# A change to a kernel

A Trainium2 kernel in raw Bass. Each change is traced through the code before it is run; then its result is given, and at the end why.

## The inputs

From the reference program:

~~~python
D_MODEL = 1024
BATCH = 1
SEQ = 256
DEPTH = 2
RET_HEADS = 4
RET_DK = 256
RET_DV = 512
RET_CHUNK = 128
ROPE_BASE = 10000.0
GN_EPS = 1e-5
NSA_HEADS = 16
NSA_KV_GROUPS = 2
NSA_HD = 64
CMP_LEN = 32
CMP_STRIDE = 16
CMP_HIDDEN = 256
SEL_BLOCK = 64
SEL_TOPK = 8
WINDOW = 512
NSA_Q_BLOCK = 64
FORCED_SCORE = 1e4
REL_BUCKETS = 32
REL_MAX_DIST = 128
FFN_HIDDEN = -(-8 * D_MODEL // (3 * 256)) * 256
EPS = 1e-6
NEG_INF = -1e30
SPLIT_SIZES = (RET_HEADS * RET_DK, RET_HEADS * RET_DK, RET_HEADS * RET_DV, RET_HEADS * RET_DV,
               NSA_HEADS * NSA_HD, 6 * NSA_KV_GROUPS * NSA_HD, 3 * NSA_HEADS, D_MODEL, D_MODEL)
C_IN = sum(SPLIT_SIZES)
CHUNK = 64
Q_BLOCK = 128
HEAD_DIM = 64
A_HEADS = 4
B_HEADS = 8
C_HEADS = 8
IDX_HEADS = 4
IDX_DIM = 64
TOPK_MAX = 256
N_BRANCHES = 3
D_FF = 4 * D_MODEL
PLE_DIM = 256
ROPE_THETA = 10000.0
A_QK = A_HEADS * 2 * HEAD_DIM
A_V = A_HEADS * 2 * HEAD_DIM
A_WIDTH = A_V
B_WIDTH = B_HEADS * HEAD_DIM
C_WIDTH = C_HEADS * HEAD_DIM
def setup_inputs(seed=0):
    out = dict(first_inputs(seed))
    for name, value in second_inputs(seed + 1).items():
        if name != "x":
            out[name + "_2"] = value
    return out
def setup_inputs(seed=0):
    import zlib
    import numpy as np
    out = dict(_drawn_inputs(seed))
    spreads = {}
    factors = {'norm_mix_g': 3.096,
     'cmp_pos_k': 8.0,
     'cmp_pos_v': 4.785,
     'norm_ffn_g': 3.227,
     'norm_final_g': 3.292,
     'a_q_norm_2': 2.772,
     'a_k_norm_2': 3.012,
     'a_lambda_2': 2.74,
     'c_q_norm_2': 8.0,
     'c_k_norm_2': 8.0,
     'idx_k_norm_2': 3.05,
     'ple_norm_2': 6.29}
    for name, (base, spread) in spreads.items():
        noise = np.random.default_rng([zlib.crc32(name.encode()), seed]).standard_normal(out[name].shape)
        drawn = base * np.exp(spread * noise) if base else spread * noise
        out[name] = __import__('jax').numpy.asarray(drawn.astype(out[name].dtype))
    for name, factor in factors.items():
        out[name] = (out[name] * factor).astype(out[name].dtype)
    return out
~~~

## The kernel

This version passes the check below. Parts that the changes do not touch are left out, as marked.

~~~python
from contextlib import ExitStack
import math
import numpy as np
# ... lines 4 to 9 stand in the diff
AX = mybir.AxisListType.X
P = 128
T = 256
D = 1024
KD = D // P
LAYERS = 2
# ... lines 16 to 21 stand in the diff
NC = (T - 32) // 16 + 1
FF = 2816
KF = FF // P
ACCS = 3
class Plan:
    def __init__(self, banks, ring):
        self.banks, self.ring, self.names, self.tiles, self.count, self.before = banks, ring, [], {}, 0, {}
    def add(self, name, tiles=0):
        self.before[name] = len(self.names)
        self.names.append(name)
        self.tiles[name] = list(range(self.count, self.count + tiles))
        self.count += tiles
    def n(self, name):
        return self.before[name]
    def bank(self, name):
        return self.before[name] % self.banks
    def units_of_bank(self, b):
# ... lines 39 to 44 stand in the diff
    for h in range(RH):
        p.add(f"qr{h}", 1)
# ... lines 47 to 76 left out
    for u in range(4):
        p.add(f"wo{u}", 1)
    p.add("norm2")
    for u in range(FF // W):
        p.add(f"fa{u}", 1)
# ... lines 82 to 88 stand in the diff
    0, 128, 256, 384, 512, 1024, 1536, 3072, 3073, 3074, 3075
C1 = 3083
def first_block(nc, outer, ring, x, x_in, w1, m1, c1, onehot, onehot_rev, flip_in, rel):
    plan = first_plan()
    UNITS = len(plan.names)
    with ExitStack() as ctx:
        def sb(name, shape):
# ... lines 96 to 122 stand in the diff
        work = sb("work", [P, 2 * 800 + 2 * 1024])
# ... lines 124 to 129 stand in the diff
        th = thb[:, 0:4, :].rearrange("p (b c) t -> p b (c t)", b=2)
        rstd = sb("rstd", [P, 2, T])
# ... lines 132 to 141 left out
        lga = ctx.enter_context(nc.psum_tensor("lga", [P, 512], F32))
        lgb = ctx.enter_context(nc.psum_tensor("lgb", [P, 512], F32))
# ... lines 144 to 154 left out
        loaded = [sem(f"tile_loaded{s}") for s in range(RING)]
        misc_in, con_in, x_in_s = sem("misc_loaded"), sem("con_loaded"), sem("x_loaded")
        row_out, bias_in, flipped, bias_set = sem("row_stored"), sem("bias_loaded"), sem("flipped"), sem("bias_set")
        tab_set, row_made, row_copied, cb_made, cb_copied = (sem(n) for n in (
            "tab_set", "row_made", "row_copied", "cb_made", "cb_copied"))
        unit_done = sem("unit_done")
        bank_read = [sem(f"bank_read{b}") for b in range(ACCS)]
        squares, h_ready, x_final = sem("squares"), sem("h_ready"), sem("x_final")
        rstd_ready, final_root = sem("rstd_ready"), sem("final_root")
        rot_added, wins_ready, gates_set = sem("rot_added"), sem("wins_ready"), sem("gates_set")
# ... lines 165 to 176 stand in the diff
            b = plan.bank(name)
            eng.wait_ge(bank_read[b], L * plan.units_of_bank(b) + plan.n(name) // ACCS + 1)
        block = ctx.enter_context(nc.Block())
        @block.sync
        def _(sp):
            sp.dma_start(x[:], x_in).then_inc(x_in_s, 16)
            sp.dma_start(con[:], c1).then_inc(con_in, 16)
            sp.dma_start(tab[0:32, :], rel).then_inc(con_in, 16)
            sp.dma_start(oh, onehot).then_inc(con_in, 16)
            sp.dma_start(ohr, onehot_rev).then_inc(con_in, 16)
            sp.dma_start(flip, flip_in).then_inc(con_in, 16)
            for L in range(LAYERS):
                if L:
                    sp.wait_ge(h_ready, L * 16)
                sp.dma_start(misc[:], m1[L]).then_inc(misc_in, 16)
                for name in plan.names:
# ... lines 193 to 204 stand in the diff
                            sp.wait_ge(row_copied, 1)
                            sp.dma_start(row_dram[:, :], rowb).then_inc(row_out, 16)
                            sp.wait_ge(row_out, 16)
                            sp.dma_start(biasr.rearrange("p (h n) -> p h n", h=NH),
# ... lines 209 to 211 left out
        def _(pe):
            mm = nc.tensor.matmul
            def begin(L, name):
                b, n = plan.bank(name), plan.n(name)
                before = L * plan.units_of_bank(b) + n // ACCS
                if before:
                    pe.wait_ge(bank_read[b], before)
                return acc[b]
            def tile(L, t):
                s = t % RING
                pe.wait_ge(loaded[s], 16 * (L * plan.tiles_of_slot(s) + t // RING + 1))
                return ring[:, s]
            def features(L, name, src, chunks=KD):
                ps = begin(L, name)
                ws = [tile(L, t) for t in plan.tiles[name]]
                for j in range(2):
                    for k in range(chunks):
# ... lines 229 to 234 stand in the diff
                for j in range(2):
                    for k in range(KD):
                        last = mm(ps[:, j, :], src[:, k, j * P:(j + 1) * P], w[:, k, :],
                                  start=(k == 0), stop=(k == KD - 1))
                last.then_inc(unit_done, 1)
            def norm(L, name, base):
                ps = begin(L, name)
                for k in range(KD):
                    if k % 2 == 0:
                        pe.wait_ge(squares, base + k // 2 + 1)
                    last = mm(ps[:, 0, :], m_one, sq[:, k, :], start=(k == 0), stop=(k == KD - 1))
                last.then_inc(unit_done, 1)
# ... lines 247 to 254 left out
            for L in range(LAYERS):
# ... lines 256 to 394 left out
                features(L, "wn3", on)
                var(3)
# ... lines 397 to 413 stand in the diff
                last = mm(acc[0][:, 0, :], m_one, sq[:, k, :], start=(k == 0), stop=(k == KD - 1))
            last.then_inc(unit_done, 1)
        @block.scalar
        def _(act):
            op = nc.scalar.activation
            def squares_of():
                for p in range(4):
                    yield p
                    op(sq[:, 2 * p:2 * p + 2, :], x[:, 2 * p:2 * p + 2, :], ACT.Square).then_inc(squares, 1)
# ... lines 423 to 427 left out
            for qt in range(2):
                src = (lga, lgb)[qt][:, 0:NC * NH].rearrange("p (n h) -> p h n", n=NC)
# ... lines 430 to 433 left out
            for L in range(LAYERS):
# ... lines 435 to 507 left out
                take_heads(3)
                square_devs(2)
# ... lines 510 to 523 stand in the diff
            op(rstd[:, 0, :], acc[0][:, 0, :], ACT.Sqrt, bias=con[:, C_EPS:C_EPS + 1]).then_inc(final_root, 1)
        @block.vector
        def _(dve):
            v = nc.vector
            links = [0]
            def linked(ins):
# ... lines 530 to 536 stand in the diff
                    v.scalar_tensor_tensor(out=h[:, k, :], in0=x[:, k, :], scalar=misc[:, gain + k:gain + k + 1],
                                           in1=rstd[:, 0, :], op0=ALU.mult, op1=ALU.mult).then_inc(h_ready, 1)
# ... lines 539 to 545 stand in the diff
                    if n >= 2:
                        dve.wait_ge(rot_added, L * 8 + n - 1)
# ... lines 548 to 563 left out
                first = gates[:, 0, :].rearrange("p (h b) -> p h b", b=3)[:, :, 0]
# ... lines 565 to 623 left out
                def take_nsa(u):
                    done(dve, L, f"wn{u}")
                    v.scalar_tensor_tensor(out=mix[:, 2 * u:2 * u + 2, :], in0=thb[:, 2 * u:2 * u + 2, :], scalar=1.0,
                                           in1=unit(f"wn{u}")[:], op0=ALU.add, op1=ALU.mult) \
                        .then_inc(read(f"wn{u}"), 1)
                for u in range(RH):
# ... lines 630 to 635 stand in the diff
                        dve.wait_ge(mix_ready, L * 4 + u - 1)
                    v.scalar_tensor_tensor(out=part[:, u % 2, :].rearrange("p (a t) -> p a t", a=2),
# ... lines 638 to 656 stand in the diff
            dve.wait_ge(final_root, 1)
            linked(v.reciprocal(rstd[:, 0, :], rstd[:, 0, :]))
# ... lines 659 to 664 left out
        def _(pool):
            g_ = nc.gpsimd
# ... lines 667 to 672 left out
            for L in range(LAYERS):
# ... lines 674 to 697 left out
                for u in range(RH):
# ... lines 699 to 701 left out
                    g_.tensor_tensor(G[:, 4 * u:4 * u + 4, :], G[:, 4 * u:4 * u + 4, :], dev[:, u % 2], ALU.mult) \
                        .then_inc(y_ready, 1)
                for u in range(4):
                    taken(pool, L, f"wr{u}")
# ... lines 706 to 711 stand in the diff
def weight_tiles(w):
    k, n = w.shape
    out = []
    for u in range(n // W):
# ... lines 716 to 778 left out
HID = 4 * D
KH = HID // P
TOP = 64
ACCS2 = 4
GONE = -3e38
QK_ITEMS = ("ik", "iq", "ck0", "ck1", "cq0", "cq1", "ak0", "ak1", "aq0", "aq1")
def second_plan():
# ... lines 786 to 823 left out
    for u in range(4):
        p.add(f"dn{u}", 4)
    p.add("norm3")
    for u in range(4):
        p.add(f"pg{u}", 1)
# ... lines 829 to 835 stand in the diff
E_ID, E_ONE, E_G1, E_G64, E_HEAD, E_ROT, E_TRI, E_NEG, E_CH, E_S01, E_SNEG, E_FREQ, E_EPS, E_EPS64 = \
# ... lines 837 to 842 left out
def second_block(nc, outer, ring, x, w2, m2, c2, pos, pt, out):
    plan = second_plan()
    UNITS = len(plan.names)
    with ExitStack() as ctx:
        def sb(name, shape, dt=F32):
            return ctx.enter_context(nc.sbuf_tensor("b_" + name, shape, dt))
        def sem(name):
# ... lines 850 to 882 stand in the diff
        sinb = sb("sinb", [P, T])
        posi = sb("posi", [P, T], I32)
        ang = mrg[:, 0, :]
        turn = mrg[:, 1:3, :]
# ... lines 887 to 900 left out
        loaded = [sem(f"tile_loaded{s}") for s in range(RING)]
        misc_in, con_in, p_in, out_stored = sem("misc_loaded"), sem("con_loaded"), sem("p_loaded"), sem("out_stored")
        unit_done = sem("unit_done")
        bank_read = [sem(f"bank_read{b}") for b in range(ACCS2)]
        angles, rope_set = sem("angles"), sem("rope_set")
        squares, h_ready, x_ple = sem("squares"), sem("h_ready"), sem("x_ple")
        qk_rstd, qk_out = sem("qk_rstd"), sem("qk_out")
        idx_done, rel_ready, chosen_ready, lam_exp = sem("idx_done"), sem("rel_ready"), sem("chosen"), sem("lam_exp")
        lam_in, lam_set = sem("lam_in"), sem("lam_set")
        z_done, ln_ready, z_read, sp_ready, zs_done, e_ready, a_ready, bo_done, yb_ready = (sem(n) for n in (
            "z_done", "ln_ready", "z_read", "sp_ready", "zs_done", "e_ready", "a_ready", "bo_done", "yb_ready"))
        c_lg, c_read, c_max, c_exp, c_coef, c_prob, c_tr, c_pt, c_av, yc_ready = (sem("c_" + n) for n in (
            "logits", "read", "max", "exp", "coef", "prob", "transposed", "probT", "values", "y"))
        a_lg, a_read, a_max, a_exp, a_coef, a_prob, a_tr, a_pt, a_av, a_raw, a_rstd, ya_ready = (
# ... lines 915 to 932 stand in the diff
            sp.dma_start(con[:], c2).then_inc(con_in, 16)
            sp.dma_start(posi[:], pos).then_inc(con_in, 16)
            for L in range(LAYERS):
# ... lines 936 to 944 stand in the diff
                            sp.wait_ge(h_ready, L * 24)
                            sp.wait_ge(x_ple, L * 4)
                        sp.dma_start(misc[:], m2[L]).then_inc(misc_in, 16)
                        sp.dma_start(pin[:], pt[L]).then_inc(p_in, 16)
            sp.wait_ge(x_ple, LAYERS * 4)
            sp.dma_start(out, x[:]).then_inc(out_stored, 16)
            sp.wait_ge(out_stored, 16)
        @block.tensor
        def _(pe):
            mm = nc.tensor.matmul
            def begin(L, name):
                b, n = plan.bank(name), plan.n(name)
                before = L * plan.units_of_bank(b) + n // ACCS2
                if before:
                    pe.wait_ge(bank_read[b], before)
                return acc[b]
            def tile(L, t):
                s = t % RING
                pe.wait_ge(loaded[s], 16 * (L * plan.tiles_of_slot(s) + t // RING + 1))
                return ring[:, s]
            def features(L, name, src, chunks=KD):
                ps = begin(L, name)
                ws = [tile(L, t) for t in plan.tiles[name]]
                for j in range(2):
                    for k in range(chunks):
# ... lines 970 to 975 stand in the diff
                for j in range(2):
                    for k in range(chunks):
                        last = mm(ps[:, j, :], w[:, k, at + j * P:at + (j + 1) * P], src[:, k, :],
                                  start=(k == 0), stop=(k == chunks - 1))
                last.then_inc(unit_done, 1)
# ... lines 981 to 988 left out
            def norm(L, name, base):
                ps = begin(L, name)
                for k in range(KD):
                    if k % 2 == 0:
                        pe.wait_ge(squares, base + k // 2 + 1)
                    last = mm(ps[:, 0, :], cmat(E_ONE), sq[:, k, :], start=(k == 0), stop=(k == KD - 1))
                last.then_inc(unit_done, 1)
# ... lines 996 to 1015 left out
            for L in range(LAYERS):
# ... lines 1017 to 1119 left out
                for n in range(AH + 2):
# ... lines 1121 to 1138 left out
                    if n >= 2:
                        m = n - 2
                        ps = begin(L, f"msa{m}")
                        pe.wait_ge(a_raw, L * AH + m + 1)
                        mm(ps[:, 0, :], cmat(E_HEAD), sqa[:, m % 2, :], start=True, stop=True).then_inc(unit_done, 1)
# ... lines 1144 to 1164 stand in the diff
        @block.scalar
        def _(act):
# ... lines 1167 to 1172 left out
            def squares_of():
                for p in range(4):
                    yield p
                    op(sq[:, 2 * p:2 * p + 2, :], x[:, 2 * p:2 * p + 2, :], ACT.Square).then_inc(squares, 1)
# ... lines 1177 to 1204 left out
            for L in range(LAYERS):
# ... lines 1206 to 1279 left out
                for n in range(AH + 2):
# ... lines 1281 to 1289 left out
                    if 1 <= n <= AH:
                        m, b = n - 1, (n - 1) % 2
                        act.wait_ge(a_tr, L * AH + n)
                        op(probT[:, b, :], tr[:, 0:384], ACT.Copy).then_inc(a_pt, 1)
# ... lines 1294 to 1297 left out
                        op(ya[:, m, :], avo[:, 0:T], ACT.Copy).then_inc(a_raw, 1)
                    if n >= 2:
                        m = n - 2
                        done(act, L, f"msa{m}")
                        if m >= 2:
                            act.wait_ge(ya_ready, L * AH + m - 1)
# ... lines 1304 to 1321 stand in the diff
        def _(dve):
            v = nc.vector
            links = [0]
            def linked(ins):
# ... lines 1326 to 1332 stand in the diff
                    v.scalar_tensor_tensor(out=h[:, k, :], in0=x[:, k, :], scalar=misc[:, gain + k:gain + k + 1],
                                           in1=rstd[:, :], op0=ALU.mult, op1=ALU.mult).then_inc(h_ready, 1)
# ... lines 1335 to 1368 left out
            for j, quarter in ((0, 0.0), (1, 0.25)):
# ... lines 1370 to 1379 left out
                ins = v.tensor_scalar(angs[:, j, :], angs[:, j, :], -3.1415925, 3.1415925, ALU.max, ALU.min)
                if j:
# ... lines 1382 to 1388 stand in the diff
                if L == 0:
                    dve.wait_ge(rope_set, 1)
# ... lines 1391 to 1455 left out
                for n in range(AH + 2):
# ... lines 1457 to 1474 left out
                        gated(L, f"bc{n}", 16 + 2 * n, n)
                    if n >= 2:
# ... lines 1477 to 1497 stand in the diff
                    v.scalar_tensor_tensor(out=pairs(part[:, u % 2, :]), in0=sg[:, 2 * u:2 * u + 2, :], scalar=1.0,
                                           in1=unit(f"pp{u}")[:], op0=ALU.add, op1=ALU.mult) \
# ... lines 1500 to 1504 left out
        def _(pool):
            g_ = nc.gpsimd
# ... lines 1507 to 1516 left out
            for L in range(LAYERS):
# ... lines 1518 to 1539 left out
                for n in range(AH):
# ... lines 1541 to 1547 left out
                    g_.tensor_tensor(aprob(0, b), aprob(0, b), aprob(1, b), ALU.add).then_inc(a_prob, 1)
                    u = n
                    taken(pool, L, f"bc{u}")
                    g_.tensor_tensor(mrg[:, 2 * u:2 * u + 2, :], mrg[:, 2 * u:2 * u + 2, :],
                                     pairs(part[:, u % 2, :]), ALU.add).then_inc(mrg_ready, 1)
                for u in range(4):
# ... lines 1554 to 1559 stand in the diff
    ik[:, 0:64] = ik[:, 64:128] = w[:, 4864:4928]
    out = weight_tiles(ik) + weight_tiles(w[:, 4608:4864])
# ... lines 1562 to 1611 left out
def program(nc, x, w1, m1, c1, onehot, onehot_rev, flip, rel, w2, m2, c2, pos, pt, out):
    with ExitStack() as outer:
        ring = outer.enter_context(nc.sbuf_tensor("ring", [P, RING, KD, W], F32))
# ... lines 1615 to 1617 left out
def kernel(**inputs):
# ... lines 1619 to 1622 left out
    first = [a[n] for n in ("w_in", "cmp_w1_k", "cmp_w1_v", "w_o_ret", "w_o_nsa", "w_out", "w_ffn_in", "w_ffn_out")]
# ... lines 1624 to 1652 left out
~~~

## The check

Each version is built for the chip and then run in the instruction-level simulator with its race detector on. The run must end, and the outputs must be finite and agree with the reference within bounds. A version can fail by a data race, a semaphore race, a deadlock, NaN or inf, wrong values, a read of memory that it has not written, or a refusal by the build. The simulator fills memory that was never written with NaN and refuses most reads of bytes that still belong to an earlier tile.

## Change 1, to the kernel above

~~~diff
--- before.py
+++ after.py
@@ -4,6 +4,7 @@
 import concourse.bass as bass
 from concourse import mybir
 F32 = mybir.dt.float32
+F32R = mybir.dt.float32r
 I32 = mybir.dt.int32
 ALU = mybir.AluOpType
 ACT = mybir.ActivationFunctionType
@@ -16,6 +17,7 @@
 W = 256
 TILE = KD * W
 RING = 6
+SPLIT = 2
 NEG = -1e30
 RH, RK, RV = 4, 256, 512
 NH, NG, HD = 16, 2, 64
@@ -39,6 +41,83 @@
         return sum(n % self.banks == b for n in range(len(self.names)))
     def tiles_of_slot(self, s):
         return sum(t % self.ring == s for t in range(self.count))
+    def last_user(self, t):
+        return [u for u in self.names if t in self.tiles[u]][-1]
+    def close(self, *phases):
+        self.phase, self.split, self.parts = {}, [], []
+        for n, (first, last) in enumerate(phases):
+            units = self.names[self.n(first):self.n(last) + 1]
+            tiles = [t for u in units for t in self.tiles[u]]
+            for i, t in enumerate(tiles):
+                self.phase[t] = (n, i, tiles)
+            self.split += tiles
+            self.parts += [t for u in units for t in self.tiles[u][:-1]]
+        return self
+class Halves:
+    def __init__(self, plan, ring, loaded, unit_done, sem):
+        self.plan, self.ring, self.loaded, self.unit_done = plan, ring, loaded, unit_done
+        self.high_done, self.low_done, self.part_done = sem("weights_high"), sem("weights_low"), sem("part_done")
+    def place(self, high, low):
+        self.high, self.low = high, low
+    def left(self, eng, L, t):
+        p = self.plan
+        if t in p.parts:
+            eng.wait_ge(self.part_done, L * len(p.parts) + p.parts.index(t) + 1)
+        else:
+            eng.wait_ge(self.unit_done, L * len(p.names) + p.n(p.last_user(t)) + 1)
+    def raw_read(self, eng, L, t):
+        eng.wait_ge(self.low_done, 2 * (L * len(self.plan.split) + self.plan.split.index(t) + 1))
+    def rows(self, t):
+        k = 6 if self.plan.last_user(t).startswith("fo") and t == self.plan.tiles[self.plan.last_user(t)][-1] else KD
+        return ((0, 4), (4, k))
+    def make_high(self, act, nc, L, ph, i):
+        tiles = next(v[2] for v in self.plan.phase.values() if v[0] == ph)
+        if i >= len(tiles):
+            return
+        t = tiles[i]
+        if i >= SPLIT:
+            self.left(act, L, tiles[i - SPLIT])
+        s = t % RING
+        act.wait_ge(self.loaded[s], 16 * (L * self.plan.tiles_of_slot(s) + t // RING + 1))
+        for a, b in self.rows(t):
+            nc.scalar.activation(self.high[ph][:, i % SPLIT, a:b, :], self.ring[:, s, a:b, :], ACT.Copy) \
+                .then_inc(self.high_done, 1)
+    def make_low(self, dve, nc, L, ph, i):
+        tiles = next(v[2] for v in self.plan.phase.values() if v[0] == ph)
+        if i >= len(tiles):
+            return
+        t = tiles[i]
+        for n, (a, b) in enumerate(self.rows(t)):
+            dve.wait_ge(self.high_done, 2 * (L * len(self.plan.split) + self.plan.split.index(t)) + n + 1)
+            nc.vector.tensor_tensor(self.low[ph][:, i % SPLIT, a:b, :], self.ring[:, t % RING, a:b, :],
+                                    self.high[ph][:, i % SPLIT, a:b, :].bitcast(F32), ALU.subtract) \
+                .then_inc(self.low_done, 1)
+    def wait_low(self, pe, L, t, n):
+        pe.wait_ge(self.low_done, 2 * (L * len(self.plan.split) + self.plan.split.index(t)) + n + 1)
+    def features(self, pe, nc, L, t, ps, operand, first=0, chunks=KD, ready=None):
+        ph, i, _ = self.plan.phase[t]
+        high, low = self.high[ph], self.low[ph]
+        hi, lo = operand
+        many = chunks > KD
+        for j in range(2):
+            for k in range(min(KD, chunks - first)):
+                if j == 0 and k % 4 == 0:
+                    self.wait_low(pe, L, t, k // 4)
+                if j == 0 and ready and k % 2 == 0:
+                    pe.wait_ge(ready[0], ready[1] + k // 2 + 1)
+                c = first + k
+                wh, wl = (w[:, i % SPLIT, k, j * P:(j + 1) * P] for w in (high, low))
+                nc.tensor.matmul(ps[:, j, :], wh, hi[:, c, :], start=(c == 0 and (j == 0 or not many)), stop=False)
+                nc.tensor.matmul(ps[:, j, :], wh, lo[:, c, :], start=False, stop=False)
+                last = nc.tensor.matmul(ps[:, j, :], wl, hi[:, c, :], start=False,
+                                        stop=(c == chunks - 1 and (j == 1 or not many)))
+        return last
+def overlay(nc, *tensors):
+    guards = [nc.sbuf_tensor(*t) for t in tensors]
+    found = [g.__enter__() for g in guards]
+    for g in reversed(guards):
+        g.__exit__(None, None, None)
+    return found
 def first_plan():
     p = Plan(ACCS, RING)
     p.add("norm1")
@@ -82,7 +161,7 @@
         p.add(f"fb{u}", 1)
     for u in range(4):
         p.add(f"fo{u}", 3)
-    return p
+    return p.close(("wo0", "fo3"))
 M_GATE, M_W2K, M_W2V, M_POSK, M_POSV, M_G1, M_G2 = 0, 384, 512, 640, 656, 672, 680
 M1 = 688
 C_ID, C_ONE, C_MEAN, C_VAR, C_COS, C_SIN, C_DT, C_ROW, C_EPS, C_EPS4, C_GF = \
@@ -96,27 +175,30 @@
             return ctx.enter_context(nc.sbuf_tensor(name, shape, F32))
         def sem(name):
             return outer.enter_context(nc.semaphore(name))
-        h = sb("h", [P, KD, T])
-        dev = h[:, :, :].rearrange("p (b c) t -> p b c t", b=2)
+        high_f, low_f, ffh, ffl, ah, al = overlay(
+            nc, ("high_f", [P, SPLIT, KD, W], F32R), ("low_f", [P, SPLIT, KD, W], F32R), ("ffh", [P, KF, T], F32R),
+            ("ffl", [P, KF + 2, T], F32R), ("ah", [P, KD, T], F32R), ("al", [P, KD, T], F32R))
         qk = sb("qk", [P, KF, T])
         qr = qk[:, 0:8, :]
         kr = qk[:, 8:16, :]
         sT = qk[:, 16:22, :].rearrange("p c t -> p (c t)").rearrange("p (h n) -> p h n", h=RH)
         vr = sb("vr", [P, 2, RH * RV])
+        G = sb("G", [P, 16, T])
+        raw = G[:, 0:4, :].rearrange("p (s g) t -> p s g t", s=2)
+        wins = G[:, 4:8, :].rearrange("p a b -> p (a b)")[:, 0:2 * NG * NC * 16] \
+            .rearrange("p (s g n a) -> p s g n a", s=2, g=NG, n=NC)
+        tha = sb("tha", [P, KD, T])
+        thb = sb("thb", [P, KD, T])
+        on = sb("on", [P, KD, T])
+        h = sb("h", [P, KD, T])
+        dev = h[:, :, :].rearrange("p (b c) t -> p b c t", b=2)
         qn = sb("qn", [P, KD, T])
         mix = qn
         ks = sb("ks", [P, 2, T])
         vs = sb("vs", [P, 2, W])
-        G = sb("G", [P, 16, T])
-        raw = G[:, 0:4, :].rearrange("p (s g) t -> p s g t", s=2)
-        wins = G[:, 4:8, :].rearrange("p a b -> p (a b)")[:, 0:2 * NG * NC * 16] \
-            .rearrange("p (s g n a) -> p s g n a", s=2, g=NG, n=NC)
         hid = sb("hid", [P, 2, 2, NG * NC])
         kc = sb("kc", [P, 16])
         vc = sb("vc", [P, P])
-        tha = sb("tha", [P, KD, T])
-        thb = sb("thb", [P, KD, T])
-        on = sb("on", [P, KD, T])
         bias = sb("bias", [P, NH, T])
         cbias = sb("cbias", [P, NH, 2, 16])
         gates = sb("gates", [P, 2, 48])
@@ -124,6 +206,9 @@
         prob = work[:, 0:1600].rearrange("p (b n) -> p b n", b=2)
         probT = work[:, 1600:3648].rearrange("p (b n) -> p b n", b=2)
         sq = work[:, 0:2048].rearrange("p (c t) -> p c t", c=KD)
+        htmp = sq
+        ft = work[:, 0:1024].rearrange("p (b n) -> p b n", b=2)
+        tf = work[:, 2048:3072].rearrange("p (b n) -> p b n", b=2)
         sqh = work[:, 0:2048].rearrange("p (b c t) -> p b c t", b=2, c=4)
         rot = work[:, 0:2048].rearrange("p (b k n) -> p b k n", b=2, k=2)
         part = work[:, 2048:3072].rearrange("p (b n) -> p b n", b=2)
@@ -165,12 +250,21 @@
         lg_done, lg_read, max_ready, exp_done, coef_ready, prob_ready, tr_done, pta, ptb, av_done, on_ready = (
             sem(n) for n in ("logits_done", "logits_read", "max_ready", "exp_done", "coef_ready", "prob_ready",
                              "transposed", "probT_a", "probT_b", "values_done", "on_ready"))
+        halves = Halves(plan, ring, loaded, unit_done, sem)
+        halves.place([high_f], [low_f])
+        high_a, low_a, ffh_ready, ffl_ready = (sem(n) for n in (
+            "operand_high", "operand_low", "ff_high", "ff_low"))
         tanh_g, dsq_ready, y_ready, mix_ready = (sem(n) for n in ("tanh_g", "dsq_ready", "y_ready", "mix_ready"))
         link = {e: sem(f"{e}_link") for e in ("dve", "act", "pool")}
         def unit(name):
             return acc[plan.bank(name)]
         def done(eng, L, name):
             eng.wait_ge(unit_done, L * UNITS + plan.n(name) + 1)
+        def raw_read(eng, L, t):
+            if t in plan.split:
+                halves.raw_read(eng, L, t)
+            else:
+                done(eng, L, plan.last_user(t))
         def read(name):
             return bank_read[plan.bank(name)]
         def taken(eng, L, name):
@@ -193,12 +287,9 @@
                     for j, t in enumerate(plan.tiles[name]):
                         s = t % RING
                         if t >= RING:
-                            last = next(u for u in plan.names if t - RING in plan.tiles[u])
-                            done(sp, L, last)
+                            raw_read(sp, L, t - RING)
                         elif L:
-                            before = max(v for v in range(plan.count) if v % RING == s)
-                            last = next(u for u in plan.names if before in plan.tiles[u])
-                            done(sp, L - 1, last)
+                            raw_read(sp, L - 1, max(v for v in range(plan.count) if v % RING == s))
                         k = 6 if name.startswith("fo") and j == 2 else KD
                         sp.dma_start(ring[:, s, 0:k, :].rearrange("p k n -> p (k n)"), w1[L, t, :, 0:k * W]).then_inc(loaded[s], 16)
                         if L == 0 and t == RING - 1:
@@ -229,6 +320,12 @@
                         last = mm(ps[:, j, :], ws[k // KD][:, k % KD, j * P:(j + 1) * P], src[:, k, :],
                                   start=(k == 0), stop=(k == chunks - 1))
                 last.then_inc(unit_done, 1)
+            def split_features(L, name, operand, chunks=KD, ready=None):
+                ps = begin(L, name)
+                tiles = plan.tiles[name]
+                for i, t in enumerate(tiles):
+                    last = halves.features(pe, nc, L, t, ps, operand, i * KD, chunks, ready)
+                    last.then_inc(unit_done if t == tiles[-1] else halves.part_done, 1)
             def tokens(L, name, src):
                 ps = begin(L, name)
                 w = tile(L, plan.tiles[name][0])
@@ -397,17 +494,15 @@
                 pe.wait_ge(y_ready, L * RH + 4)
                 for u in range(4):
                     features(L, f"wr{u}", G, 16)
-                pe.wait_ge(mix_ready, L * 4 + 4)
-                for u in range(4):
-                    features(L, f"wo{u}", mix)
+                for u in range(4):
+                    split_features(L, f"wo{u}", (ah, al), ready=None if u else (low_a, L * 8))
                 norm(L, "norm2", L * 8 + 4)
-                pe.wait_ge(h_ready, L * 16 + 16)
                 for u in range(FF // W):
-                    features(L, f"fa{u}", h)
-                    features(L, f"fb{u}", h)
-                taken(pe, L, f"fb{FF // W - 1}")
-                for u in range(4):
-                    features(L, f"fo{u}", qk, KF)
+                    split_features(L, f"fa{u}", (ah, al), ready=None if u else (low_a, L * 8 + 4))
+                    split_features(L, f"fb{u}", (ah, al))
+                pe.wait_ge(ffl_ready, (L + 1) * (FF // W))
+                for u in range(4):
+                    split_features(L, f"fo{u}", (ffh, ffl), KF)
             pe.wait_ge(bank_read[0], LAYERS * plan.units_of_bank(0))
             for k in range(KD):
                 pe.wait_ge(squares, LAYERS * 8 + k // 2 + 1)
@@ -510,14 +605,34 @@
                 head_root(2)
                 square_devs(3)
                 head_root(3)
+                for i in range(SPLIT):
+                    halves.make_high(act, nc, L, 0, i)
+                for p in range(4):
+                    act.wait_ge(mix_ready, L * 4 + p + 1)
+                    op(ah[:, 2 * p:2 * p + 2, :], mix[:, 2 * p:2 * p + 2, :], ACT.Copy).then_inc(high_a, 1)
                 for p in squares_of():
+                    halves.make_high(act, nc, L, 0, p + SPLIT)
                     taken(act, L, f"wo{p}")
                 root("norm2", L)
+                for p in range(4):
+                    act.wait_ge(h_ready, L * 16 + 8 + 2 * p + 2)
+                    op(ah[:, 2 * p:2 * p + 2, :], htmp[:, 2 * p:2 * p + 2, :], ACT.Copy).then_inc(high_a, 1)
+                def ff_high(u):
+                    taken(act, L, f"fb{u}")
+                    op(ffh[:, 2 * u:2 * u + 2, :], ft[:, u % 2, :].rearrange("p (a t) -> p a t", a=2), ACT.Copy) \
+                        .then_inc(ffh_ready, 1)
                 for u in range(FF // W):
+                    halves.make_high(act, nc, L, 0, 4 + 2 * u + SPLIT)
                     done(act, L, f"fa{u}")
                     if u >= 2:
                         taken(act, L, f"fb{u - 2}")
-                    op(th[:, u % 2, :], unit(f"fa{u}")[:], ACT.Silu).then_inc(read(f"fa{u}"), 1)
+                    op(tf[:, u % 2, :], unit(f"fa{u}")[:], ACT.Silu).then_inc(read(f"fa{u}"), 1)
+                    if u:
+                        ff_high(u - 1)
+                    halves.make_high(act, nc, L, 0, 5 + 2 * u + SPLIT)
+                ff_high(FF // W - 1)
+                for i in range(12):
+                    halves.make_high(act, nc, L, 0, 4 + 2 * (FF // W) + i + SPLIT)
             for p in squares_of():
                 taken(act, LAYERS - 1, f"fo{p}")
             act.wait_ge(unit_done, LAYERS * UNITS + 1)
@@ -530,7 +645,7 @@
                 links[0] += 1
                 ins.then_inc(link["dve"], 1)
                 dve.wait_ge(link["dve"], links[0])
-            def norm(L, name, gain):
+            def norm(L, name, gain, h):
                 taken(dve, L, name)
                 linked(v.reciprocal(rstd[:, 0, :], rstd[:, 0, :]))
                 for k in range(KD):
@@ -539,7 +654,7 @@
             dve.wait_ge(con_in, 80)
             for L in range(LAYERS):
                 dve.wait_ge(misc_in, 16 * (L + 1))
-                norm(L, "norm1", M_G1)
+                norm(L, "norm1", M_G1, h)
                 for n in range(8):
                     name = f"{'qk'[n // 4]}r{n % 4}"
                     done(dve, L, name)
@@ -630,6 +745,8 @@
                     deviations(u)
                     take_nsa(u)
                     head_rstd(u)
+                for i in range(SPLIT):
+                    halves.make_low(dve, nc, L, 0, i)
                 for u in range(4):
                     done(dve, L, f"wr{u}")
                     if u >= 2:
@@ -638,19 +755,34 @@
                                            in0=tha[:, 2 * u:2 * u + 2, :], scalar=1.0,
                                            in1=unit(f"wr{u}")[:], op0=ALU.add, op1=ALU.mult) \
                         .then_inc(read(f"wr{u}"), 1)
+                def low_halves(src, base):
+                    for p in range(4):
+                        dve.wait_ge(high_a, L * 8 + base + p + 1)
+                        c = slice(2 * p, 2 * p + 2)
+                        v.tensor_tensor(al[:, c, :], src[:, c, :], ah[:, c, :].bitcast(F32), ALU.subtract) \
+                            .then_inc(low_a, 1)
+                low_halves(mix, 0)
                 for u in range(4):
                     done(dve, L, f"wo{u}")
                     v.scalar_tensor_tensor(out=x[:, 2 * u:2 * u + 2, :], in0=unit(f"wo{u}")[:], scalar=0.5,
                                            in1=x[:, 2 * u:2 * u + 2, :], op0=ALU.mult, op1=ALU.add) \
                         .then_inc(read(f"wo{u}"), 1)
-                norm(L, "norm2", M_G2)
+                    halves.make_low(dve, nc, L, 0, u + SPLIT)
+                norm(L, "norm2", M_G2, htmp)
+                low_halves(htmp, 4)
                 for u in range(FF // W):
+                    halves.make_low(dve, nc, L, 0, 4 + 2 * u + SPLIT)
                     done(dve, L, f"fb{u}")
                     taken(dve, L, f"fa{u}")
-                    v.tensor_tensor(qk[:, 2 * u:2 * u + 2, :], unit(f"fb{u}")[:],
-                                    th[:, u % 2, :].rearrange("p (a t) -> p a t", a=2), ALU.mult) \
+                    if u >= 2:
+                        dve.wait_ge(ffl_ready, L * (FF // W) + u - 1)
+                    v.tensor_tensor(ft[:, u % 2, :].rearrange("p (a t) -> p a t", a=2), unit(f"fb{u}")[:],
+                                    tf[:, u % 2, :].rearrange("p (a t) -> p a t", a=2), ALU.mult) \
                         .then_inc(read(f"fb{u}"), 1)
-                for u in range(4):
+                    halves.make_low(dve, nc, L, 0, 5 + 2 * u + SPLIT)
+                for u in range(4):
+                    for i in range(3):
+                        halves.make_low(dve, nc, L, 0, 4 + 2 * (FF // W) + 3 * u + i + SPLIT)
                     done(dve, L, f"fo{u}")
                     v.tensor_tensor(x[:, 2 * u:2 * u + 2, :], unit(f"fo{u}")[:], x[:, 2 * u:2 * u + 2, :], ALU.add) \
                         .then_inc(read(f"fo{u}"), 1)
@@ -706,6 +838,11 @@
                     g_.tensor_tensor(mix[:, 2 * u:2 * u + 2, :], mix[:, 2 * u:2 * u + 2, :],
                                      part[:, u % 2, :].rearrange("p (a t) -> p a t", a=2), ALU.add) \
                         .then_inc(mix_ready, 1)
+                for u in range(FF // W):
+                    pool.wait_ge(ffh_ready, L * (FF // W) + u + 1)
+                    c = slice(2 * u, 2 * u + 2)
+                    g_.tensor_tensor(ffl[:, c, :], ft[:, u % 2, :].rearrange("p (a t) -> p a t", a=2),
+                                     ffh[:, c, :].bitcast(F32), ALU.subtract).then_inc(ffl_ready, 1)
 def chunked(w):
     k, n = w.shape
     return w.reshape(k // P, P, n).transpose(1, 0, 2)
@@ -829,7 +966,7 @@
     for u in range(4):
         p.add(f"pp{u}", 1 if u == 0 else 0)
         p.tiles[f"pp{u}"] = p.tiles["pp0"]
-    return p
+    return p.close(("wo0", "pg3"))
 N_IW, N_GAIN, N_SUB, N_LAM, N_G1, N_G2, N_G3, N_LINIT, N_LREST = 0, 32, 37, 38, 294, 302, 310, 318, 319
 M2 = 320
 GAIN_OF = {"ik": 0, "ck": 1, "cq": 2, "ak": 3, "aq": 4}
@@ -850,33 +987,38 @@
             return outer.enter_context(nc.semaphore("b_" + name))
         def pairs(ap):
             return ap.rearrange("p (a t) -> p a t", a=2)
-        h = sb("h", [P, KD, T])
+        high_f, low_f, hidh, hidl, _, al, ah = overlay(
+            nc, ("b_high_f", [P, SPLIT, KD, W], F32R), ("b_low_f", [P, SPLIT, KD, W], F32R),
+            ("b_hidh", [P, KH, T], F32R), ("b_hidl", [P, KH, T], F32R), ("b_gap", [P, 8, T], F32),
+            ("b_al", [P, KD, T], F32R), ("b_ah", [P, KD, T], F32R))
         qkv = sb("qkv", [P, 36, T])
         cq, ck, aq, ak, bq, bk = (qkv[:, 4 * i:4 * i + 4, :] for i in range(6))
         av, bv, cv = (qkv[:, 24 + 4 * i:28 + 4 * i, :].rearrange("p a b -> p (a b)")
                       .rearrange("p (j n) -> p j n", j=2) for i in range(3))
-        iq = sb("iq", [P, 2, T])
-        ik = sb("ik", [P, T])
-        iw = sb("iw", [P, 2, 4])
         gates = sb("gates", [P, 24, T])
         rel = gates[:, 0:6, :].rearrange("p a b -> p (a b)")
         sg = gates[:, 0:8, :]
         ya, yb, yc = (sb(f"y{c}", [P, 4, T]) for c in "abc")
         mrg = sb("mrg", [P, KD, T])
         qkw = sb("qkw", [P, 3, 2, 512])
-        score = sb("score", [P, 384])
-        mx8 = sb("mx8", [P, 2, 8])
-        chosen = sb("chosen", [P, 384])
         att = sb("att", [P, 4608])
+        h = sb("h", [P, KD, T])
+        iq = sb("iq", [P, 2, T])
         lnb = att[:, 0:768].rearrange("p (b n) -> p b n", b=2)
         spb = att[:, 768:1536].rearrange("p (b n) -> p b n", b=2)
         eb = att[:, 1536:2304].rearrange("p (b n) -> p b n", b=2)
         prob = att[:, 2304:3840].rearrange("p (b n) -> p b n", b=2)
         probT = att[:, 3840:4608].rearrange("p (b n) -> p b n", b=2)
-        sq = att[:, 0:2048].rearrange("p (c t) -> p c t", c=KD)
+        sq = htmp = att[:, 1024:3072].rearrange("p (c t) -> p c t", c=KD)
         sqa = att[:, 0:512].rearrange("p (b n) -> p b n", b=2)
         rsa = att[:, 512:1024].rearrange("p (b n) -> p b n", b=2)
+        ft = att[:, 1024:2048].rearrange("p (b n) -> p b n", b=2)
         part = sb("part", [P, 2, 512])
+        ik = sb("ik", [P, T])
+        iw = sb("iw", [P, 2, 4])
+        score = sb("score", [P, 384])
+        mx8 = sb("mx8", [P, 2, 8])
+        chosen = sb("chosen", [P, 384])
         rstd = sb("rstd", [P, T])
         stat = sb("stat", [P, 2, 3, 4])
         cosb = sb("cosb", [P, T])
@@ -915,18 +1057,25 @@
             sem("a_" + n) for n in ("logits", "read", "max", "exp", "coef", "prob", "transposed", "probT", "values",
                                     "raw", "rstd", "y"))
         mrg_ready, relu_ready = sem("mrg_ready"), sem("relu_ready")
+        halves = Halves(plan, ring, loaded, unit_done, sem)
+        halves.place([high_f], [low_f])
+        high_a, low_a, hidh_ready, hidl_ready = (sem(n) for n in (
+            "operand_high", "operand_low", "hidden_high", "hidden_low"))
         link = {e: sem(f"{e}_link") for e in ("dve", "act", "pool")}
         def unit(name):
             return acc[plan.bank(name)]
         def done(eng, L, name):
             eng.wait_ge(unit_done, L * UNITS + plan.n(name) + 1)
+        def raw_read(eng, L, t):
+            if t in plan.split:
+                halves.raw_read(eng, L, t)
+            else:
+                done(eng, L, plan.last_user(t))
         def read(name):
             return bank_read[plan.bank(name)]
         def taken(eng, L, name):
             b = plan.bank(name)
             eng.wait_ge(bank_read[b], L * plan.units_of_bank(b) + plan.n(name) // ACCS2 + 1)
-        def last_user(t):
-            return [u for u in plan.names if t in plan.tiles[u]][-1]
         block = ctx.enter_context(nc.Block())
         @block.sync
         def _(sp):
@@ -936,9 +1085,9 @@
                 for t in range(plan.count):
                     s = t % RING
                     if t >= RING:
-                        done(sp, L, last_user(t - RING))
+                        raw_read(sp, L, t - RING)
                     elif L:
-                        done(sp, L - 1, last_user(max(v for v in range(plan.count) if v % RING == s)))
+                        raw_read(sp, L - 1, max(v for v in range(plan.count) if v % RING == s))
                     sp.dma_start(ring[:, s, :, :].rearrange("p k n -> p (k n)"), w2[L, t]).then_inc(loaded[s], 16)
                     if t == RING - 1:
                         if L:
@@ -970,6 +1119,12 @@
                         last = mm(ps[:, j, :], ws[k // KD][:, k % KD, j * P:(j + 1) * P], src[:, k, :],
                                   start=(k == 0), stop=(k == chunks - 1))
                 last.then_inc(unit_done, 1)
+            def split_features(L, name, operand, chunks=KD, ready=None):
+                ps = begin(L, name)
+                tiles = plan.tiles[name]
+                for i, t in enumerate(tiles):
+                    last = halves.features(pe, nc, L, t, ps, operand, i * KD, chunks, ready)
+                    last.then_inc(unit_done if t == tiles[-1] else halves.part_done, 1)
             def narrow(L, name, src, chunks, at):
                 ps = begin(L, name)
                 w = tile(L, plan.tiles[name][0]).rearrange("p k n -> p (k n)").rearrange("p (k n) -> p k n", k=chunks)
@@ -1144,21 +1299,17 @@
                 pe.wait_ge(ya_ready, (L + 1) * AH)
                 for u in range(4):
                     narrow(L, f"ba{u}", ya, 4, (u % 2) * W)
-                pe.wait_ge(mrg_ready, (L + 1) * 8)
-                for u in range(4):
-                    features(L, f"wo{u}", mrg)
+                for u in range(4):
+                    split_features(L, f"wo{u}", (ah, al), ready=None if u else (low_a, L * 12))
                 norm(L, "norm2", L * 12 + 4)
-                pe.wait_ge(h_ready, L * 24 + 16)
                 for u in range(HID // W):
-                    features(L, f"up{u}", h)
-                for u in range(HID // W - ACCS2, HID // W):
-                    taken(pe, L, f"up{u}")
-                for u in range(4):
-                    features(L, f"dn{u}", qkv, KH)
+                    split_features(L, f"up{u}", (ah, al), ready=None if u else (low_a, L * 12 + 4))
+                pe.wait_ge(hidl_ready, (L + 1) * (HID // W))
+                for u in range(4):
+                    split_features(L, f"dn{u}", (hidh, hidl), KH)
                 norm(L, "norm3", L * 12 + 8)
-                pe.wait_ge(h_ready, L * 24 + 24)
-                for u in range(4):
-                    features(L, f"pg{u}", h)
+                for u in range(4):
+                    split_features(L, f"pg{u}", (ah, al), ready=None if u else (low_a, L * 12 + 8))
                 pe.wait_ge(p_in, 16 * (L + 1))
                 for u in range(4):
                     narrow(L, f"pp{u}", pin, 2, u * W)
@@ -1304,18 +1455,42 @@
                         op(rsa[:, m % 2, :], unit(f"msa{m}")[:, 0, :], ACT.Sqrt, bias=con[:, E_EPS:E_EPS + 1]) \
                             .then_inc(read(f"msa{m}"), 1)
                 act.wait_ge(ya_ready, (L + 1) * AH)
+                for i in range(SPLIT):
+                    halves.make_high(act, nc, L, 0, i)
+                def high_halves(src, p):
+                    op(ah[:, 2 * p:2 * p + 2, :], src[:, 2 * p:2 * p + 2, :], ACT.Copy).then_inc(high_a, 1)
+                for p in range(4):
+                    act.wait_ge(mrg_ready, L * 8 + 4 + p + 1)
+                    high_halves(mrg, p)
                 for p in squares_of():
+                    halves.make_high(act, nc, L, 0, p + SPLIT)
                     taken(act, L, f"wo{p}")
                 root(L, "norm2")
+                for p in range(4):
+                    act.wait_ge(h_ready, L * 24 + 8 + 2 * p + 2)
+                    high_halves(htmp, p)
+                def hidden_high(u):
+                    taken(act, L, f"up{u}")
+                    op(hidh[:, 2 * u:2 * u + 2, :], pairs(ft[:, u % 2, :]), ACT.Copy).then_inc(hidh_ready, 1)
                 for u in range(HID // W):
+                    halves.make_high(act, nc, L, 0, 4 + u + SPLIT)
                     done(act, L, f"up{u}")
                     if u >= 2:
                         taken(act, L, f"up{u - 2}")
                     op(pairs(part[:, u % 2, :]), unit(f"up{u}")[:], ACT.Relu).then_inc(relu_ready, 1)
+                    if u:
+                        hidden_high(u - 1)
+                hidden_high(HID // W - 1)
                 for p in squares_of():
+                    for i in range(4):
+                        halves.make_high(act, nc, L, 0, 4 + HID // W + 4 * p + i + SPLIT)
                     taken(act, L, f"dn{p}")
                 root(L, "norm3")
-                for u in range(4):
+                for p in range(4):
+                    act.wait_ge(h_ready, L * 24 + 16 + 2 * p + 2)
+                    high_halves(htmp, p)
+                for u in range(4):
+                    halves.make_high(act, nc, L, 0, 20 + HID // W + u + SPLIT)
                     done(act, L, f"pg{u}")
                     op(sg[:, 2 * u:2 * u + 2, :], unit(f"pg{u}")[:], ACT.Tanh, scale=0.5).then_inc(read(f"pg{u}"), 1)
         @block.vector
@@ -1326,7 +1501,7 @@
                 links[0] += 1
                 ins.then_inc(link["dve"], 1)
                 dve.wait_ge(link["dve"], links[0])
-            def norm(L, name, gain):
+            def norm(L, name, gain, h):
                 taken(dve, L, name)
                 linked(v.reciprocal(rstd[:, :], rstd[:, :]))
                 for k in range(KD):
@@ -1382,7 +1557,7 @@
                     ins.then_inc(angles, 1)
             for L in range(LAYERS):
                 dve.wait_ge(misc_in, 16 * (L + 1))
-                norm(L, "norm1", N_G1)
+                norm(L, "norm1", N_G1, h)
                 l4 = misc[:, N_LAM:N_LAM + 256].rearrange("p (a b d) -> p a b d", a=2, b=2)
                 linked(v.tensor_tensor(lamp[:], l4[:, :, 0, :], l4[:, :, 1, :], ALU.mult))
                 v.tensor_reduce(lam[:, 0:2], lamp[:], AX, ALU.add).then_inc(lam_in, 1)
@@ -1477,21 +1652,40 @@
                         head_norm(L, n - 2)
                 for u in range(4):
                     gated(L, f"ba{u}", 2 * u, 4 + u)
+                    if u < SPLIT:
+                        halves.make_low(dve, nc, L, 0, u)
+                def low_halves(src, base):
+                    for p in range(4):
+                        dve.wait_ge(high_a, L * 12 + base + p + 1)
+                        c = slice(2 * p, 2 * p + 2)
+                        v.tensor_tensor(al[:, c, :], src[:, c, :], ah[:, c, :].bitcast(F32), ALU.subtract) \
+                            .then_inc(low_a, 1)
+                low_halves(mrg, 0)
                 for u in range(4):
                     done(dve, L, f"wo{u}")
                     v.scalar_tensor_tensor(out=x[:, 2 * u:2 * u + 2, :], in0=unit(f"wo{u}")[:], scalar=0.5,
                                            in1=x[:, 2 * u:2 * u + 2, :], op0=ALU.mult, op1=ALU.add) \
                         .then_inc(read(f"wo{u}"), 1)
-                norm(L, "norm2", N_G2)
+                    halves.make_low(dve, nc, L, 0, u + SPLIT)
+                norm(L, "norm2", N_G2, htmp)
+                low_halves(htmp, 4)
                 for u in range(HID // W):
                     dve.wait_ge(relu_ready, L * (HID // W) + u + 1)
-                    v.tensor_tensor(qkv[:, 2 * u:2 * u + 2, :], pairs(part[:, u % 2, :]), unit(f"up{u}")[:], ALU.mult) \
+                    if u >= 2:
+                        dve.wait_ge(hidl_ready, L * (HID // W) + u - 1)
+                    v.tensor_tensor(pairs(ft[:, u % 2, :]), pairs(part[:, u % 2, :]), unit(f"up{u}")[:], ALU.mult) \
                         .then_inc(read(f"up{u}"), 1)
-                for u in range(4):
+                    halves.make_low(dve, nc, L, 0, 4 + u + SPLIT)
+                for u in range(4):
+                    for i in range(4):
+                        halves.make_low(dve, nc, L, 0, 4 + HID // W + 4 * u + i + SPLIT)
                     done(dve, L, f"dn{u}")
                     v.tensor_tensor(x[:, 2 * u:2 * u + 2, :], unit(f"dn{u}")[:], x[:, 2 * u:2 * u + 2, :], ALU.add) \
                         .then_inc(read(f"dn{u}"), 1)
-                norm(L, "norm3", N_G3)
+                norm(L, "norm3", N_G3, htmp)
+                low_halves(htmp, 8)
+                for u in range(4):
+                    halves.make_low(dve, nc, L, 0, 20 + HID // W + u + SPLIT)
                 for u in range(4):
                     done(dve, L, f"pp{u}")
                     taken(dve, L, f"pg{u}")
@@ -1554,6 +1748,11 @@
                     taken(pool, L, f"ba{u}")
                     g_.tensor_tensor(mrg[:, 2 * u:2 * u + 2, :], mrg[:, 2 * u:2 * u + 2, :],
                                      pairs(part[:, u % 2, :]), ALU.add).then_inc(mrg_ready, 1)
+                for u in range(HID // W):
+                    pool.wait_ge(hidh_ready, L * (HID // W) + u + 1)
+                    c = slice(2 * u, 2 * u + 2)
+                    g_.tensor_tensor(hidl[:, c, :], pairs(ft[:, u % 2, :]), hidh[:, c, :].bitcast(F32), ALU.subtract) \
+                        .then_inc(hidl_ready, 1)
 def second_weights(i, w_in, w_br_a, w_br_b, w_br_c, w_out, w_up, w_down, w_gate, w_proj):
     w = w_in[i]
     ik = np.zeros((D, W), np.float32)
~~~

### Trace

1. Hunks in order.
   - Adds `F32R` and `SPLIT = 2`. `Plan` gains `last_user` and `close`.
   - `Halves` makes a rounded high part and a remainder of each weight tile. Its semaphores are `high_done`, `low_done`, `part_done`.
   - `overlay` allocates tensors, releases them, and lets later tensors reuse the bytes.
   - First block: overlay of `high_f, low_f, ffh, ffl, ah, al`; the other tensors are reordered; `htmp`, `ft`, `tf` become views of `work`.
   - Sync frees ring slots through `raw_read`. PE uses `split_features` for wo/fa/fb/fo. Scalar, vector and pool get the producers.
   - Second block: the same for wo/up/dn/pg, with `sq` moved to `att[:, 1024:3072]` and `hidh/hidl` in place of `qkv`.

2. First overlay, in bytes per partition. `high_f` 0..16384, `low_f` ..32768, `ffh` (22 chunks) ..55296, `ffl` (24) ..79872, `ah` ..88064, `al` ..96256. The later tensors are `qk` ..22528, `vr` ..38912, `G` ..55296, `tha` ..63488, `thb` ..71680, `on` ..79872, `h` ..88064, `qn` ..96256. Both end at 96256, so space does not grow. Pairings: `high_f` on qr/kr, `low_f` on sT and part of vr, `ffh` on the vr tail and G, `ffl` on tha/thb/on, `ah` on h, `al` exactly on `qn`, which is `mix`.

3. Is live data overwritten? `make_high` 0 and 1 follow `head_root(3)`, which needs PE's `var(3)`, issued after the retention products. The Trainium skill's TensorE page has MATMULs completing in program order, so qr, kr, sT and vr are dead. `ffh` is written after norm2, when the wr units have read G. `ffl` waits on `ffh_ready`, after thb and on were used. `ah` over `dev` waits on `mix_ready`, behind wr and so behind `y_ready`. Closed.

4. `low_halves(mix, 0)` writes `al` over its own input. Chunk p of `al` has the same bytes as chunk p of `mix`, and the scalar read is finished by `dve.wait_ge(high_a, L * 8 + base + p + 1)`. It is an exact elementwise in-place operation.

5. Second overlay. `high_f` ..16384, `low_f` ..32768, `hidh` ..65536, `hidl` ..98304, gap ..106496, `al` ..114688, `ah` ..122880. Later tensors: `qkv` ..36864, `gates` ..61440, ya/yb/yc ..73728, `mrg` ..81920, `qkw` ..94208, `att` ..112640, `h` ..120832, `iq` ..122880. The gap is `att[1024:3072]`, exactly `htmp`; `ft` is inside it, so `hidl` (up to att element 1024) and `al` (from 3072) miss it. `sg` in gates is written after dn, when `hidh` is dead. `al` and `ah` cover the second `prob` buffer, probT, h and iq, whose readers precede the last `ya_ready`. `mrg` under `hidl` is read before up0. Closed.

6. Tile sequence, first block. Split tiles: wo 4, fa/fb 22, fo 12, total 38. Highs made: 0,1; p+2 gives 2..5; 6+2u and 7+2u give 6..27; then 28..39, where 38 and 39 return. Lows: 0,1; 2..5; 6..27; 28 onward. Both run once and in order, two increments each, matching `2 * (... index(t)) + n + 1`. Second block: 4+16+16+4 = 40. Highs: 0,1; 2..5; 6..21; 22..37; 38,39. Lows are the same.

7. Deadlock at the first `make_low`? DVE waits for high 0 before reading wr0. High 0 needs wo0 loaded. With wr tiles a..a+7, wo0 is a+8 and its slot is freed by a+2, which is wr1; wo1 by a+3, also wr1. Wr0 to wr2 use three banks whose previous units were read before the wr loop, so PE reaches wr1 without DVE. Closed.

8. Wo phase. Act at p=0 makes high 2 after `left(0)`, wo0 done, then waits `taken wo0`. DVE reads wo0, signals, then makes low 2. PE wo2 needs that low and wo3 needs wo0's bank. High 5 needs wo3 done. No cycle.

9. Fa/fb phase. u=0: high 6 after fa0, Silu, high 7 after fb0. DVE: low 6, product, low 7. u=1: high 8 after fa1, Silu, `ff_high(0)` after fb0 was taken. DVE u=2 waits `ffl_ready` L*11+1, from pool after `ff_high(0)`, already issued. Last trip u=10: highs 26 and 27 wait fa10 and fb10; `ff_high(10)` follows DVE's product, and PE waits for all eleven `ffl_ready`. High 28 needs the first fo0 part, high 30 needs fo0 done, and fo0 uses tiles 26..28, which have their lows. Closed.

10. Second block. DVE low 0 and 1 come after gated ba0 and ba1. Act has passed `ya_ready`, and wo0's and wo1's slots belong to tiles before the two ba tiles. Up u: high 6+u after up{u}; low 6+u follows DVE's product; up{u+2} uses it. DVE u needs `hidl_ready` u-1, whose `hidden_high(u-2)` was issued in act trip u-1. Dn: highs 22..25 wait for dn0's tiles 20..23, the last being `unit_done`. Pg: highs 38 and 39 wait pg0 and pg1, whose tiles 36 and 37 were made during dn. Closed.

11. Slot reuse. Raw ring: low tile done implies both highs done, so `raw_read` covers both readers. High and low slots: act waits `left(i-2)`, and DVE inherits it through `high_done`. DVE's read of high i precedes PE's `wait_low` for both halves, so high i+2 cannot overtake it. For fo's third tile, `rows` gives (0,4),(4,6) and PE runs k=0..5, so unwritten rows 6 and 7 are not read.

12. PSUM flags. `acc` is one bank holding both j halves. With 8 chunks each j starts at c=0; j=1 clears bits after j=0 is complete, and data stays. With 22 or 32 chunks the tiles alternate j, and only j=0 has start. The Trainium skill's PSUM page says bits cleared over the bank make the next matmul without start overwrite, so j=1 begins correctly. The two further products of c=0 accumulate. The final stop is on the last j=1 product.

13. Operand legality. Both matmul operands are `F32R` from producers that write `F32R` (scalar Copy, vector and pool subtract); subtraction inputs are bitcast to F32. Pool reads SBUF only. hi·hi, hi·lo and lo·hi leave out only lo·lo.

14. Scratch. `htmp` shares `sq`; norm2 is written after act's root, so PE has read it. `ft` overwrites htmp chunks after DVE waited for all eight `high_a`, and its own reads are covered by `done(dve, L, f"fb{u}")`, behind PE's `low_a` waits in fa0. `tf` shares `part`, last read by pool before `mix_ready`, which act waited for. In the second block `part` is reused by Relu after all eight `mrg_ready`. Counts fit: `high_a` 8 and 12 per layer, `h_ready` 16 and 24.

15. Next layer. H over `ah`/`al` is written after norm1, behind fo3 or pp3 on PE. Lines that might write G, qkw or constants in the overlaid bytes at a layer's start are left out and not judged.

16. Forecast: no fault found. The riskiest access is `high_f` and `low_f` over qk/vr while ring slots now wait on vector work. It closes by `head_root(3)` behind `var(3)` and by `left(act, L, tiles[i - SPLIT])`. Remaining risk is in left-out views and in how released tensors are treated. A pass is expected.

Verdict before the run: it passes the check (chance of passing: 80 in 100).

### Result

The version passed the check.

## Why change 1 passed

A near version read memory that it had not written, or went out of bounds:

~~~text
RuntimeError: Attempt to read data for sbuf tensor b_hidl (id: 39) accessed memory that's potentially conflicting with
  - b_att (line 985, 
~~~

From that version to this one:

~~~diff
--- before.py
+++ after.py
@@ -990,5 +990,5 @@
         high_f, low_f, hidh, hidl, _, al, ah = overlay(
             nc, ("b_high_f", [P, SPLIT, KD, W], F32R), ("b_low_f", [P, SPLIT, KD, W], F32R),
-            ("b_hidh", [P, KH, T], F32R), ("b_hidl", [P, KH, T], F32R), ("b_gap", [P, 6, T], F32),
+            ("b_hidh", [P, KH, T], F32R), ("b_hidl", [P, KH, T], F32R), ("b_gap", [P, 8, T], F32),
             ("b_al", [P, KD, T], F32R), ("b_ah", [P, KD, T], F32R))
         qkv = sb("qkv", [P, 36, T])
@@ -1004,4 +1004,5 @@
         att = sb("att", [P, 4608])
         h = sb("h", [P, KD, T])
+        iq = sb("iq", [P, 2, T])
         lnb = att[:, 0:768].rearrange("p (b n) -> p b n", b=2)
         spb = att[:, 768:1536].rearrange("p (b n) -> p b n", b=2)
@@ -1009,10 +1010,9 @@
         prob = att[:, 2304:3840].rearrange("p (b n) -> p b n", b=2)
         probT = att[:, 3840:4608].rearrange("p (b n) -> p b n", b=2)
-        sq = htmp = att[:, 0:2048].rearrange("p (c t) -> p c t", c=KD)
+        sq = htmp = att[:, 1024:3072].rearrange("p (c t) -> p c t", c=KD)
         sqa = att[:, 0:512].rearrange("p (b n) -> p b n", b=2)
         rsa = att[:, 512:1024].rearrange("p (b n) -> p b n", b=2)
         ft = att[:, 1024:2048].rearrange("p (b n) -> p b n", b=2)
         part = sb("part", [P, 2, 512])
-        iq = sb("iq", [P, 2, T])
         ik = sb("ik", [P, T])
         iw = sb("iw", [P, 2, 4])
~~~

The easiest place to break is scratch that the Scalar engine fills while PE still multiplies from `hidl`. During the down projection `squares_of()` writes `sq` pair 0 once `taken(act, L, f"dn{p}")` passes for dn0, yet dn1 to dn3 still read every chunk of `hidl`.

Bytes per partition: `hidl` spans 65536 to 98304 and `att` 94208 to 112640. They share 4096 bytes: `att` elements 0 to 1023, `hidl` chunks 28 to 31. `htmp = att[:, 1024:3072]` spans 98304 to 106496, exactly the 8-chunk `b_gap`, and `al` starts at 106496. So neither squares nor `htmp` touch `hidl`.

The near version had `sq = htmp = att[:, 0:2048]`, 94208 to 102400, so squares 0 and 1 fell on chunks 28 to 31. Its message names a read of `b_hidl` conflicting with `b_att`; the pair is likely a dn1 matmul and the square after dn0. Moving `sq` up makes it end at 106496, past the old gap's end at 104448. The gap therefore grows to 8, `ah` ends at 122880, and `iq` (120832 to 122880) moves under that tail. The deciding rule, that overlaid bytes may not be rewritten while the other name is still read, comes from the code and the message.

On a chip. No chip run of this version is shown, and a pass in the simulator leaves that open.

The trace in hindsight. The forecast was right. Step 5 decided it: its offsets recount correctly, and "exactly `htmp`" holds, with `hidl` ending at element 1024 and `al` starting at 3072. It never names the norm3 squares, written while dn1 to dn3 read `hidl`, and step 14 treats only norm2's use, so the real hazard is closed by layout alone. Step 16 ranks `high_f` and `low_f` as riskiest instead. One clause is false: step 9 says that fo0's tiles 26..28 have their lows, but only 26 and 27 do when fo0 starts. High 28 waits for fo0's first part, as the same step says, and low 28 is made in DVE's fo loop. The phase still closes, because `part_done` is signalled after the first tile. Steps 3, 5 and 7 rest partly on left-out lines: the retention products, the last readers of `prob` and `probT`, and the reads before the wr units. The pass settles step 15's doubt and the handling of released tensors for the simulator only.

To carry over. When tensors are overlaid on the bytes of others, map each view in bytes and check every writer of a shared scratch view, including squares for the next norm made while PE still reads the overlaid operand. Moving the view may also require moving the gap and what lies under the tail.
